# A change to a kernel

A Trainium2 kernel in raw Bass. Each change is traced through the code before it is run; then its result is given, and at the end why.

## The inputs

From the reference program:

~~~python
D_MODEL = 1024
BATCH = 1
SEQ = 512
DEPTH = 2
HEAD_DIM = 64
D_CONV = 512
D_LRU = 512
N_CONV_GROUPS = D_CONV // HEAD_DIM
N_LRU_HEADS = D_LRU // HEAD_DIM
D_MIX = D_CONV + D_LRU
D_IN = 3 * D_CONV + 2 * D_LRU
CONV_A_WIDTH = 3
CONV_B_WIDTH = 4
LRU_C = 8.0
D_FF = 3072
N_EXPERTS = 8
TOP_K = 2
D_FF_EXPERT = 3584
MOE_BLOCK = 128
N_DENSE = (DEPTH + 1) // 2
N_MOE = DEPTH // 2
EPS = 1e-6
kernel_name = "hymba_conv_rglru_moe_trunk"
_drawn_inputs = setup_inputs
def setup_inputs(seed: int = 0) -> dict:
    key = jax.random.key(seed)
    ks = jax.random.split(key, 24)
    f32 = jnp.float32
    def nrm(k, shape, fan_in):
        return jax.random.normal(k, shape, f32) * (fan_in ** -0.5)
    def gain(k, shape):
        return 1.0 + 0.05 * jax.random.normal(k, shape, f32)
    def small(k, shape):
        return 0.02 * jax.random.normal(k, shape, f32)
    u = jax.random.uniform(ks[10], (DEPTH, D_LRU), f32, 0.9, 0.999)
    s_root = u ** (1.0 / LRU_C)
    lam = jnp.log(s_root) - jnp.log1p(-s_root)
    return {
        "x": jax.random.normal(ks[0], (BATCH, SEQ, D_MODEL), f32),
        "norm_mix_g": gain(ks[1], (DEPTH, D_MODEL)),
        "w_in": nrm(ks[2], (DEPTH, D_MODEL, D_IN), D_MODEL),
        "conv_a_w": nrm(ks[3], (DEPTH, CONV_A_WIDTH, D_CONV), CONV_A_WIDTH),
        "conv_a_b": small(ks[4], (DEPTH, D_CONV)),
        "conv_b_w": nrm(ks[5], (DEPTH, CONV_B_WIDTH, D_LRU), CONV_B_WIDTH),
        "conv_b_b": small(ks[6], (DEPTH, D_LRU)),
        "lru_w_r": nrm(ks[7], (DEPTH, N_LRU_HEADS, HEAD_DIM, HEAD_DIM), HEAD_DIM),
        "lru_b_r": small(ks[8], (DEPTH, D_LRU)),
        "lru_w_i": nrm(ks[9], (DEPTH, N_LRU_HEADS, HEAD_DIM, HEAD_DIM), HEAD_DIM),
        "lru_b_i": small(ks[11], (DEPTH, D_LRU)),
        "lru_lambda": lam,
        "mix_out_g": gain(ks[12], (DEPTH, D_MIX)),
        "w_out": nrm(ks[13], (DEPTH, D_MIX, D_MODEL), D_MIX),
        "norm_ffn_g": gain(ks[14], (DEPTH, D_MODEL)),
        "ffn_w1": nrm(ks[15], (N_DENSE, D_MODEL, D_FF), D_MODEL),
        "ffn_w3": nrm(ks[16], (N_DENSE, D_MODEL, D_FF), D_MODEL),
        "ffn_w2": nrm(ks[17], (N_DENSE, D_FF, D_MODEL), D_FF),
        "router_w": nrm(ks[18], (N_MOE, D_MODEL, N_EXPERTS), D_MODEL),
        "expert_w1": nrm(ks[19], (N_MOE, N_EXPERTS, D_MODEL, D_FF_EXPERT), D_MODEL),
        "expert_w3": nrm(ks[20], (N_MOE, N_EXPERTS, D_MODEL, D_FF_EXPERT), D_MODEL),
        "expert_w2": nrm(ks[21], (N_MOE, N_EXPERTS, D_FF_EXPERT, D_MODEL), D_FF_EXPERT),
        "final_g": gain(ks[22], (D_MODEL,)),
    }
def setup_inputs(seed=0):
    import zlib
    import numpy as np
    out = dict(_drawn_inputs(seed))
    spreads = {}
    factors = {'lru_b_r': 4.31, 'lru_b_i': 5.647}
    for name, (base, spread) in spreads.items():
        noise = np.random.default_rng([zlib.crc32(name.encode()), seed]).standard_normal(out[name].shape)
        drawn = base * np.exp(spread * noise) if base else spread * noise
        out[name] = __import__('jax').numpy.asarray(drawn.astype(out[name].dtype))
    for name, factor in factors.items():
        out[name] = (out[name] * factor).astype(out[name].dtype)
    return out
~~~

## The kernel

This version passes the check below. Parts that the changes do not touch are left out, as marked.

~~~python
from contextlib import ExitStack
import concourse.bass as bass
from concourse import mybir
P = 128
F32 = mybir.dt.float32
F32R = mybir.dt.float32r
U32 = mybir.dt.uint32
I32 = mybir.dt.int32
ALU = mybir.AluOpType
ACT = mybir.ActivationFunctionType
AX = mybir.AxisListType.X
D = 1024
T = 512
KD = D // P
# ... lines 15 to 18 left out
E = 8
EPS = 1e-6
RAW, CONV = 3, 6
UNIT = 2048
MIX_UNITS = 14
SECTIONS = (3, 4, 2, 0, 1)
OUT_ORDER = (0, 2, 3, 1)
# ... lines 26 to 32 stand in the diff
F0 = 2
FFN_BASE = MIX_UNITS
MIX1_BASE = FFN_BASE + 2 * 3 * FFN_G
# ... lines 36 to 42 stand in the diff
                  lru_w_i, lru_b_i, lru_lambda, mix_out_g, w_out, norm_ffn_g, ffn_w1, ffn_w3, ffn_w2,
                  router_w, expert_w1, expert_w3, expert_w2, final_g, out):
    with ExitStack() as ctx:
# ... lines 46 to 49 left out
        raw = sb("raw", [P, RAW, UNIT], F32)
        whi = sb("whi", [P, CONV, UNIT], F32R)
        wlo = sb("wlo", [P, CONV, UNIT], F32R)
        XN = sb("XN", [P, 2, KD, T], F32R)
        RES = sb("RES", [P, TB, D], F32)
        OV = sb("OV", [P, 8192], F32)
        hid = sb("hid", [P, 2, 2 * HALF], F32R)
        ident = sb("ident", [P, P], F32)
# ... lines 58 to 62 left out
        RW = sb("RW", [P, KD, 2 * E], F32R)
# ... lines 64 to 70 left out
        sizes = sb("sizes", [1, E], I32)
        table = sb("table", [1, 8], I32)
        PS = ctx.enter_context(nc.psum_tensor("PS", [P, 8, 512], F32))
        mhalf, eps1, tiny, warm = (small[:, i:i + 1] for i in range(4))
        Y = OV[:, 0:4096].rearrange("p (t n) -> p t n", t=KD)
        xc = OV[:, 4096:5120].rearrange("p (c n) -> p c n", c=2)
        sq = OV[:, 5632:6656].rearrange("p (c n) -> p c n", c=2)
        tT, tq, tS, tu = (OV[:, 5120 + 512 * i:5632 + 512 * i] for i in range(4))
        BD = OV[:, 7168:8192].rearrange("p (g j n) -> p g j n", g=2, j=JT)
        xt = OV[:, 0:2048].rearrange("p (b n) -> p b n", b=2)
# ... lines 81 to 91 stand in the diff
        eio = r3[15]
        vec = rt[14]
        m1, i1, m2, i2, gd, zero8 = (vec[:, a:b] for a, b in ((0, 4), (4, 8), (8, 12), (12, 16), (16, 20), (24, 32)))
        extra, cum, cumx, cbase = (rt[12][:, 8 * i:8 * i + 8] for i in range(4))
        pre = OV[:, 6848:6888]
# ... lines 97 to 102 stand in the diff
        names = """x0 x1 x2 x3 raw00 raw01 raw10 raw11 raw20 raw21 prm_in bd_in gB0_in gB_in gF_in rw_in
          const_ok bd_zero step prm_T prm_ok lam_exp sp_ok rw_hi rw_ok warm_up
          ss_done mean_done rs_done xt_done xT_done xhi_done xlo_done x_stored
# ... lines 106 to 111 stand in the diff
        s = {n: sem(n) for n in names}
        def lanes(v):
# ... lines 114 to 117 left out
        e1_v, e3_v, e2_v = (w[0].rearrange("e (k p) n -> p e k n", p=P) for w in (expert_w1, expert_w3, expert_w2))
# ... lines 119 to 126 left out
        def mix_gate(eng, l, i):
            if i >= CONV:
                eng.wait_ge(s["z_done"], 10 * l + i - CONV + 1)
            elif l > 0:
                for n in ("w1_done", "w3_done", "w2_done"):
# ... lines 132 to 152 stand in the diff
            with eng.Fori(0, MORE) as j:
                with eng.If(j < n_more):
                    visit(j + E, *args)
                with eng.Else():
                    eng.nop()
        block = ctx.enter_context(nc.Block())
        @block.sync
        def _(sp):
            def load(u0, du, src, parts):
                for h in range(2):
                    if not (isinstance(du, int) and u0 + du < RAW):
                        sp.wait_ge(s["lo_done"], du * 2 + (2 * (u0 - RAW) + h + 1))
                    sp.dma_start(raw[:, u0 % RAW, half(h)].rearrange("p (a b) -> p a b", a=parts // 2),
                                 src[:, h * parts // 2:(h + 1) * parts // 2, :]).then_inc(s[f"raw{u0 % RAW}{h}"], 16)
            for b in range(TB):
                sp.dma_start(RES[:, b, :], x[0, b * P:(b + 1) * P, :]).then_inc(s[f"x{b}"], 16)
            sp.wait_ge(s["prm_in"], 128)
            def mixer_units(l):
# ... lines 171 to 173 left out
                for i, o in enumerate(OUT_ORDER):
                    load(base_of[l] + 10 + i, 0, wout_v[l][:, 2 * o:2 * o + 2, :], 2)
            def group(u0, du, g, a1, a3, a2):
# ... lines 177 to 187 stand in the diff
                    group(FFN_BASE, h * (3 * FFN_G) + g * 3, g, lambda c: w1_v[:, :, c], lambda c: w3_v[:, :, c],
# ... lines 189 to 208 stand in the diff
            sp.wait_ge(s["out_done"], 16 * TB)
        @block.scalar
        def _(act):
# ... lines 212 to 221 left out
            act.dma_start(gB, norm_mix_g[0].partition_broadcast(P)).then_inc(s["gB0_in"], 16)
# ... lines 223 to 228 stand in the diff
                    act.wait_ge(s[f"raw{r}{h}"], q * 16 + 16 * (u0 // RAW + 1))
                    act.activation(whi[:, u0 % CONV, half(h)], raw[:, r, half(h)],
                                   ACT.Copy).then_inc(s["hi_done"], 1)
# ... lines 232 to 316 left out
            def hidden(u0, du, q, f0, df, n):
                def ahead(i, k):
                    unit, h = (3 * i + k) // 2, (3 * i + k) % 2
                    group_gate(act, unit % 3, f0 + 2 + 2 * (unit // 3), df)
                    split(u0 + unit, du, q, (h,))
                for i in range(4):
                    b, f = i % 2, f0 + i
                    act.wait_ge(s["w1_done"], df + (f + 1))
                    act.activation(c1[:, b, 0:n], PS[:, b, n:2 * n], ACT.Copy).then_inc(s["c1_done"], 1)
                    ahead(i, 0)
                    act.wait_ge(s["s1_done"], df + (f + 1))
                    act.activation(sl[:, b, 0:n], s1[:, b, 0:n], ACT.Silu).then_inc(s["sl_done"], 1)
                    act.wait_ge(s["w3_done"], df + (f + 1))
                    act.activation(c3[:, b, 0:n], PS[:, 2 + b, n:2 * n], ACT.Copy).then_inc(s["c3_done"], 1)
                    ahead(i, 1)
                    act.wait_ge(s["hm_done"], df + (f + 1))
                    act.wait_ge(s["w2_done"], df + (f - 1))
# ... lines 334 to 359 stand in the diff
                norm(2 * l, (lambda b: (s[f"x{b}"], 16)) if l == 0 else (lambda b: (s["y_evac"], 4)))
                for i in range(2 if l == 0 else 3, CONV):
                    mix_split(l, i)
                if l == 0:
                    act.wait_ge(s["rw_in"], 16)
                    act.activation(RW[:, :, 0:E], praw, ACT.Copy).then_inc(s["rw_hi"], 1)
# ... lines 366 to 369 left out
                nxt = (FFN_BASE, MOE_BASE)[l]
                for i in range(2):
# ... lines 372 to 378 stand in the diff
                        with act.Fori(0, FFN_G // 2) as g:
                            hidden(FFN_BASE + 3 + h * 3 * FFN_G, g * 6, g * 2, F0 + h * 2 * FFN_G, g * 4, HALF)
            act.wait_ge(s["log_done"], 1)
            act.activation(r3[0], PS[:, 0, 0:64].rearrange("p (b e) -> p b e", b=TB)[:, :, E:2 * E],
                           ACT.Copy).then_inc(s["log_sb"], 1)
            act.wait_ge(s["gd_ok"], 1)
            act.activation(gates[:, 1, :], gd, ACT.Exp).then_inc(s["gate_exp"], 1)
# ... lines 386 to 393 stand in the diff
        @block.vector
# ... lines 395 to 400 stand in the diff
                ins.then_inc(s["step"], 1)
                dve.wait_ge(s["step"], steps[0])
            def split(u0, du, halves=(0, 1)):
                w = u0 % CONV
                for h in halves:
                    dve.wait_ge(s["hi_done"], du * 2 + (2 * u0 + h + 1))
                    dve.tensor_tensor(wlo[:, w, half(h)], raw[:, u0 % RAW, half(h)], whi[:, w, half(h)].bitcast(F32),
                                      ALU.subtract).then_inc(s["lo_done"], 1)
# ... lines 409 to 442 left out
            def conv(dst, src, w, bias, width, last):
                step(dve.tensor_scalar(dst, src, prm[:, w(width - 1):w(width - 1) + 1], prm[:, bias:bias + 1],
                                       ALU.mult, ALU.add))
                for back in range(1, width):
                    c = w(width - 1 - back)
                    ins = dve.scalar_tensor_tensor(dst[:, back:T], src[:, 0:T - back], prm[:, c:c + 1],
# ... lines 449 to 479 left out
            def mixer(l):
                for jj in range(2):
# ... lines 482 to 498 left out
                    for c in range(2):
                        j = 2 * jj + c
                        ins = dve.tensor_tensor(tu, Y[:, j, :], PS[:, bank(5 * jj + 3) + c, :], ALU.mult)
# ... lines 502 to 532 left out
            def hidden(u0, du, f0, df, n):
                def ahead(i, k):
                    unit, h = (3 * i + k) // 2, (3 * i + k) % 2
                    group_gate(dve, unit % 3, f0 + 2 + 2 * (unit // 3), df)
                    split(u0 + unit, du, (h,))
                for i in range(4):
                    b, f = i % 2, f0 + i
                    dve.wait_ge(s["c1_done"], df + (f + 1))
                    dve.tensor_tensor(s1[:, b, 0:n], PS[:, b, 0:n], c1[:, b, 0:n],
                                      ALU.add).then_inc(s["s1_done"], 1)
                    ahead(i, 0)
                    dve.wait_ge(s["c3_done"], df + (f + 1))
                    dve.tensor_tensor(hm[:, b, 0:n], PS[:, 2 + b, 0:n], c3[:, b, 0:n],
                                      ALU.add).then_inc(s["s3_done"], 1)
                    dve.wait_ge(s["s3_done"], df + (f + 1))
                    dve.wait_ge(s["sl_done"], df + (f + 1))
                    dve.tensor_tensor(hm[:, b, 0:n], hm[:, b, 0:n], sl[:, b, 0:n],
# ... lines 550 to 579 stand in the diff
                                  ALU.subtract).then_inc(s["rw_ok"], 1)
                step(dve.tensor_scalar(prm2[:, 0:16], prm[:, C_BR:C_BR + 16], 0.5, None, ALU.mult))
                step(dve.tensor_scalar(lamw[:, 16:24], lam, -2.0, 0.0, ALU.mult, ALU.max))
# ... lines 583 to 597 left out
            dve.scalar_tensor_tensor(lamw[:, 0:8], lam, -1.0, lam, ALU.mult, ALU.max).then_inc(s["prm_ok"], 1)
            for l in range(LAYERS):
# ... lines 600 to 604 left out
                mixer(l)
                nxt = (FFN_BASE, MOE_BASE)[l]
# ... lines 607 to 613 stand in the diff
                            hidden(FFN_BASE + 3 + h * 3 * FFN_G, g * 6, F0 + h * 2 * FFN_G, g * 4, HALF)
                        dve.wait_ge(s["w2_done"], F0 + (h + 1) * 2 * FFN_G)
                        for c in range(2):
                            r = RES[:, 2 * h + c, :].rearrange("p (a n) -> p a n", a=2)
                            dve.tensor_tensor(r, r, PS[:, 4 + 2 * c:6 + 2 * c, :],
                                              ALU.add).then_inc(s["y_evac"], 1)
# ... lines 620 to 641 left out
            for b in range(TB):
                ins = dve.tensor_tensor(pre3[:, b + 1, :], pre3[:, b, :], r3[10][:, b, :], ALU.add)
                if b < TB - 1:
                    step(ins)
            ins.then_inc(s["sel_ok"], 1)
            dve.wait_ge(s["sel_ok"], 1)
            dve.tensor_tensor(gd, m2, m1, ALU.subtract).then_inc(s["gd_ok"], 1)
            step(dve.memset(zero8, 0.0))
            step(dve.memset(yt[0:WIN - P, 1, :], 0.0))
            dve.wait_ge(s["pos_done"], 1)
            step(dve.tensor_copy(pos, PS[:, 1, 0:40]))
# ... lines 653 to 660 stand in the diff
            for d in range(2, DEEP + 1):
                step(dve.scalar_tensor_tensor(extra, count, float(WIN * d), extra, ALU.is_gt, ALU.add))
            step(dve.tensor_tensor_scan(cum, extra, zero8, 0.0, ALU.add, ALU.add))
# ... lines 664 to 676 left out
            for n, k in enumerate((k1, k2)):
                step(dve.tensor_tensor(eq, ad, k, ALU.mult))
                step(dve.tensor_reduce((i1, i2)[n], eq, AX, ALU.add))
                ins = dve.tensor_copy(addr[:, n, :], (i1, i2)[n])
# ... lines 681 to 692 left out
            dve.tensor_copy(table[:, :], ev[0:1, 0:8]).then_inc(s["table_ok"], 1)
            dve.wait_ge(s["gate_exp"], 1)
            step(dve.tensor_scalar(gates[:, 0, :], gates[:, 1, :], 1.0, None, ALU.add))
# ... lines 696 to 703 stand in the diff
                if b < TB:
                    g1, g2 = (raw[:, b % RAW, D * i:D * i + D] for i in range(2))
# ... lines 706 to 717 left out
        def _(pool):
# ... lines 719 to 805 left out
            def held(semaphore, value):
                pool.wait_ge(semaphore, value)
# ... lines 808 to 814 stand in the diff
                held(s["idx_ok"], 1 if first else v + 1)
                for n, (a, b) in enumerate(blocks):
                    pool.indirect_dma_start(gath[0:b - a, n, :], None, x_tok[:, :],
                                            bass.IndirectOffsetOnAxis(idx[0:b - a, n:n + 1], 0)
                                            ).then_inc(s["gath_in"], 16)
            def visit(i):
                gather(i + 1)
                held(s["y_evac"], i * 2 + 6)
                for n, (a, b) in enumerate(blocks):
                    pool.dma_start(y_v[a:b, bass.ds(i, 1), :].rearrange("s v n -> s (v n)"),
                                   yt[0:b - a, n, :]).then_inc(s["y_stored"], 16)
                held(s["y_stored"], i * 32 + 48)
                held(s["gath_in"], i * 32 + 64)
# ... lines 828 to 832 left out
            for b in range(TB):
                if b >= RAW:
                    pool.wait_ge(s["fin_acc"], b - RAW + 1)
# ... lines 836 to 841 left out
        @block.tensor
# ... lines 843 to 848 stand in the diff
                n = q * TB + b
                if b >= 2:
# ... lines 851 to 853 left out
                elif q == 2:
                    pe.wait_ge(s["y_evac"], 4)
# ... lines 856 to 860 left out
                for k in range(KD):
                    ins = pe.transpose(PS[:, 4 + 2 * (b % 2) + k // 4, (k % 4) * P:(k % 4 + 1) * P],
                                       xt[:, b % 2, k * P:(k + 1) * P], ident[:, :])
                ins.then_inc(s["xT_done"], 1)
            def z_tile(l, i, c):
                w = (base_of[l] + i) % CONV
                o = PS[:, bank(i) + c, :]
                for k in range(KD):
# ... lines 869 to 871 left out
                    ins = mm(o, wlo[:, w, a], XN[:, 0, k, :], False, k == KD - 1)
# ... lines 873 to 895 left out
            def stat(l, p):
# ... lines 897 to 899 left out
                for c in range(2):
                    ins = mm(PS[:, 6 + c, :], groups[:, :], sq[:, c, :], True, True)
                ins.then_inc(s["stat_done"], 1)
            def mixer(l):
# ... lines 904 to 918 left out
                for b, places in ((0, range(6)), (1, range(6)), (0, (6, 7)), (1, (6, 7)), (2, range(8)), (3, range(8))):
# ... lines 920 to 927 left out
                    for pos in places:
# ... lines 929 to 935 left out
                        for xs, ws in ((0, whi), (0, wlo), (1, whi)):
                            for h in range(2):
                                a = (pos % 2) * D + h * 512
                                ins = mm(PS[:, 2 * (b % 2) + h, :], XN[:, xs, t, cols], ws[:, w, a:a + 512],
# ... lines 940 to 946 left out
            def up(u0, du, f0, df, t, n, xo):
                b = t % 2
                for part, done, free in ((0, "w1_done", "s1_done"), (1, "w3_done", "s3_done")):
# ... lines 950 to 953 left out
                    bk = 2 * part + b
                    w = u % CONV
                    for k in range(KD):
                        a = slice(k * 256 + b * P, k * 256 + b * P + P)
                        mm(PS[:, bk, 0:2 * n], whi[:, w, a], XN[:, :, k, xo:xo + n], k == 0, False)
                        ins = mm(PS[:, bk, 0:n], wlo[:, w, a], XN[:, 0, k, xo:xo + n], False, k == KD - 1)
                    ins.then_inc(s[done], 1)
            def down(u0, du, f0, df, t, blocks, first, last):
                b = t % 2
                u = u0 + 3 * (t // 2) + 2
                if b == 0:
                    pe.wait_ge(s["lo_done"], du * 2 + 2 * (u + 1))
# ... lines 966 to 978 stand in the diff
                            ins = mm(PS[:, 4 + 2 * n + h, :], hid[:, b, xs * HALF + lo:xs * HALF + hi], ws[:, w, a:a + 512],
                                     first and xs == 0 and ws is whi, last and xs == 1)
                ins.then_inc(s["w2_done"], 1)
            def channel_mixer(u0, du, f0, df, tiles, n, xo, free, between=None, early=None):
                blocks = ((0, P), (P, n)) if n > P else ((0, P),)
                up(u0, du, f0, df, 0, n, xo)
                if early:
                    early()
                up(u0, du, f0, df, 1, n, xo)
                if early:
                    pe.wait_ge(s["xlo_done"], 8)
                if free is not None:
                    pe.wait_ge(s["y_evac"], free)
                down(u0, du, f0, df, 0, blocks, True, False)
                loops = (tiles - 4) // 4
                with pe.Fori(0, loops) as it:
                    for d in range(2, 6):
                        up(u0, it * 6 + du, f0, it * 4 + df, d, n, xo)
                        down(u0, it * 6 + du, f0, it * 4 + df, d - 1, blocks, False, False)
                for t in range(4 * loops + 2, tiles):
                    up(u0, du, f0, df, t, n, xo)
                    down(u0, du, f0, df, t - 1, blocks, False, False)
                if between:
                    between()
# ... lines 1003 to 1019 stand in the diff
            mixer(0)
# ... lines 1021 to 1029 left out
            for b in range(TB):
                c = 2 * E * b
                for k in range(KD):
                    mm(PS[:, 0, c:c + 2 * E], XN[:, 0, k, b * P:(b + 1) * P], RW[:, k, :], k == 0, False)
                    ins = mm(PS[:, 0, c:c + E], XN[:, 1, k, b * P:(b + 1) * P], RW[:, k, 0:E], False, k == KD - 1)
            ins.then_inc(s["log_done"], 1)
            pe.wait_ge(s["sel_ok"], 1)
            mm(PS[:, 1, 0:32], tri[:, :], rt[10], True, False)
# ... lines 1038 to 1045 stand in the diff
def kernel(**inputs):
    import numpy as np
# ... lines 1048 to 1059 left out
~~~

## The check

Each version is built for the chip and then run in the instruction-level simulator with its race detector on. The run must end, and the outputs must be finite and agree with the reference within bounds. A version can fail by a data race, a semaphore race, a deadlock, NaN or inf, wrong values, a read of memory that it has not written, or a refusal by the build. The simulator fills memory that was never written with NaN and refuses most reads of bytes that still belong to an earlier tile.

## Change 1, to the kernel above

~~~diff
--- before.py
+++ after.py
@@ -26,7 +26,11 @@
 FFN_G, MOE_G = 3072 // 256, 3584 // 256
 HALF = T // 2
 WIN = 192
-SIZES = (128, 160, WIN)
+EXT = WIN - P
+GROUP = 512
+GROUPS = 3584 // GROUP
+UNITS = 6 * GROUPS
+LEAD = 5
 MORE = (2 * T - 1) // WIN
 DEEP = (T - 1) // WIN
 VIS = E + MORE + 1
@@ -36,7 +40,8 @@
 MOE_BASE = MIX1_BASE + MIX_UNITS
 MOE_F = F0 + 2 * 2 * FFN_G
 BIG = 3.0e38
-assert WIN - P <= P // 2
+assert EXT <= P // 2
+assert UNITS % CONV == 0 and CONV % RAW == 0 and CONV == 6
 C_CAW, C_CAB, C_CBW, C_CBB, C_BR, C_BI, C_LAM, C_MG, C_END = 0, 24, 32, 64, 72, 80, 88, 96, 112
 C_HBR, C_HBI, C_SP2 = 0, 8, 16
 def build_program(nc, x, norm_mix_g, w_in, conv_a_w, conv_a_b, conv_b_w, conv_b_b, lru_w_r, lru_b_r,
@@ -81,11 +86,15 @@
         junk = OV[:, 2048:4096].rearrange("p (b n) -> p b n", b=2)
         gB = OV[:, 4096:5120]
         prow = OV[:, 5120:5248]
+        XF = XN.rearrange("p a k n -> p (a k n)")
+        XH, XL, XE = (XF[:, D * i:D * i + D].rearrange("p (k n) -> p k n", n=P) for i in range(3))
+        hidH, hidL, hidE = (XF[:, 3 * D + GROUP * i:3 * D + GROUP * i + GROUP] for i in range(3))
+        hidE3 = hidE.rearrange("p (t n) -> p t n", n=P)
         c1, s1, sl, c3, hm = (OV[:, 512 * i:512 * i + 512].rearrange("p (b n) -> p b n", b=2) for i in range(5))
         gath = OV[:, 2560:4608].rearrange("p (b n) -> p b n", b=2)
         yt = OV[:, 4608:6656].rearrange("p (b n) -> p b n", b=2)
         c1c = OV[:, 0:2048].rearrange("p (b n) -> p b n", b=2)
-        ylo = OV[0:WIN - P, 0:1024].rearrange("p (a n) -> p a n", a=2)
+        sA, hM, sE, hE, tE = (OV[:, GROUP * i:GROUP * i + GROUP] for i in range(5))
         gF = OV[:, 7168:8192]
         rt = [OV[:, 6656 + 32 * i:6688 + 32 * i] for i in range(16)]
         r3 = [v.rearrange("p (b e) -> p b e", b=TB) for v in rt]
@@ -97,6 +106,8 @@
         pos = OV[:, 6912:6952]
         lamw = OV[:, 6656:6784]
         praw = OV[:, 5248:5312].rearrange("p (k e) -> p k e", k=KD)
+        e_T = PS[:, 2:4, :].rearrange("p a (k n) -> p (a k) n", n=P)
+        h_T = PS[:, 3, :].rearrange("p (t n) -> p t n", n=P)
         x_tok = nc.dram_tensor("x_tok", [T, D], F32)
         y_rows = nc.dram_tensor("y_rows", [VIS * WIN, D], F32)
         l_rows = nc.dram_tensor("l_rows", [WIN * VIS, 1], U32)
@@ -106,6 +117,7 @@
           hi_done lo_done z_done xc_ready gr_used gc_used xa_used gate_done tr_done ti_done T_done S_done
           yout_done sq_done stat_done rt_done yn_done yhi_done ylo_done wout_done res_done
           w1_done w3_done w2_done c1_done s1_done sl_done c3_done s3_done hm_done hh_done hl_done
+          unit_used a_free h_done T_ready hid_hi hid_ok e_up e_sum e_gate e_lin
           y_part y_evac gath_in gT_done ghi_done glo_done y_stored
           log_done log_sb gd_ok gate_exp sel_ok pos_done addr_ok list_zero zero_out list_out lists_in idx_ok turns sizes_ok table_ok
           stream_end fin0 fin1 fin2 fin3 fin_acc fin_ready out_done""".split()
@@ -132,21 +144,16 @@
                     eng.wait_ge(s[n], MOE_F)
         def group_gate(eng, part, f, df):
             eng.wait_ge(s[("w1_done", "w3_done", "w2_done")[part]], df + (f - 2))
-        def hid_lo(n):
-            if n == HALF:
-                return ((HALF, 0, n),)
-            return ((HALF, 0, P),) + (((n, P, n),) if n > P else ())
+        def unit_free(eng, du, n):
+            eng.wait_ge(s["unit_used"], du + (n + 1))
         def first_windows(eng, visit):
             eng.wait_ge(s["sizes_ok"], 1)
             with eng.Fori(0, E) as v:
-                c = eng.value_load(sizes[0:1, bass.ds(v, 1)], min_val=0, max_val=len(SIZES) - 1)
+                c = eng.value_load(sizes[0:1, bass.ds(v, 1)], min_val=0, max_val=1)
                 with eng.If(c < 1):
-                    visit(v, SIZES[0])
+                    visit(v, False)
                 with eng.Else():
-                    with eng.If(c < 2):
-                        visit(v, SIZES[1])
-                    with eng.Else():
-                        visit(v, SIZES[2])
+                    visit(v, True)
         def further_windows(eng, visit, *args):
             eng.wait_ge(s["table_ok"], 1)
             n_more = eng.value_load(table[0:1, 7:8], min_val=0, max_val=MORE)
@@ -177,11 +184,24 @@
                 load(u0, du, a1(bass.ds(g * 256, 256)), KD)
                 load(u0 + 1, du, a3(bass.ds(g * 256, 256)), KD)
                 load(u0 + 2, du, a2(bass.ds(g * 2, 2)), 2)
-            def expert_group(e, g, du):
-                def of(v, a, b):
-                    return v[:, bass.ds(e, 1), a, b].rearrange("p e k n -> p (e k) n")
-                group(MOE_BASE, du, g, lambda c: of(e1_v, slice(0, KD), c), lambda c: of(e3_v, slice(0, KD), c),
-                      lambda k: of(e2_v, k, slice(0, D)))
+            def expert(i, e):
+                def up_units(v, n0, g, du):
+                    for q in range(2):
+                        load(MOE_BASE + n0 + q, du,
+                             v[:, bass.ds(e, 1), 4 * q:4 * q + 4, bass.ds(g * GROUP, GROUP)]
+                             .rearrange("p e k n -> p (e k) n"), 4)
+                def down_units(n0, g, du):
+                    for q in range(2):
+                        load(MOE_BASE + n0 + q, du,
+                             e2_v[:, bass.ds(e, 1), bass.ds(g * 4 + 2 * q, 2), :]
+                             .rearrange("p e k n -> p (e k) n"), 2)
+                up_units(e1_v, 0, 0, i * UNITS)
+                up_units(e3_v, 2, 0, i * UNITS)
+                with sp.Fori(1, GROUPS) as g:
+                    up_units(e1_v, -2, g, i * UNITS + g * 6)
+                    up_units(e3_v, 0, g, i * UNITS + g * 6)
+                    down_units(2, g - 1, i * UNITS + g * 6)
+                down_units(UNITS - 2, GROUPS - 1, i * UNITS)
             mixer_units(0)
             with sp.Fori(0, 2) as h:
                 with sp.Fori(0, FFN_G) as g:
@@ -189,20 +209,19 @@
                           lambda k: w2_v[:, k, :])
             mixer_units(1)
             with sp.Fori(0, E) as v:
-                with sp.Fori(0, MOE_G) as g:
-                    expert_group(v, g, v * (3 * MOE_G) + g * 3)
+                expert(v, v)
             sp.wait_ge(s["table_ok"], 1)
             n_more = sp.value_load(table[0:1, 7:8], min_val=0, max_val=MORE)
-            expert_group(sp.value_load(table[0:1, 0:1], min_val=0, max_val=E - 1), 0, E * 3 * MOE_G)
             with sp.Fori(0, MORE) as j:
                 with sp.If(j < n_more):
-                    e = sp.value_load(table[0:1, bass.ds(j, 1)], min_val=0, max_val=E - 1)
-                    with sp.Fori(1, MOE_G) as g:
-                        expert_group(e, g, j * (3 * MOE_G) + g * 3 + E * 3 * MOE_G)
-                    after = sp.value_load(table[0:1, bass.ds(j + 1, 1)], min_val=0, max_val=E - 1)
-                    expert_group(after, 0, j * (3 * MOE_G) + (E + 1) * 3 * MOE_G)
+                    expert(j + E, sp.value_load(table[0:1, bass.ds(j, 1)], min_val=0, max_val=E - 1))
                 with sp.Else():
                     sp.nop()
+            for n in range(LEAD):
+                u = MOE_BASE + E * UNITS + n
+                for h in range(2):
+                    sp.wait_ge(s["lo_done"], n_more * (2 * UNITS) + (2 * (u - RAW) + h + 1))
+                    sp.sem_inc(s[f"raw{u % RAW}{h}"], 16)
             for b in range(TB):
                 sp.wait_ge(s["fin_ready"], b + 1)
                 sp.dma_start(out[0, b * P:(b + 1) * P, :], RES[:, b, :]).then_inc(s["out_done"], 16)
@@ -223,6 +242,7 @@
             act.dma_start(praw, router_w[0].rearrange("(k p) e -> p k e", p=P)).then_inc(s["rw_in"], 16)
             for n in ("c1_done", "sl_done", "c3_done", "hh_done"):
                 act.sem_inc(s[n], F0)
+            act.sem_inc(s["a_free"], 1)
             def split(u0, du, q, halves=(0, 1)):
                 r = u0 % RAW
                 for h in halves:
@@ -334,26 +354,76 @@
                     act.activation(hid[:, b, 0:n], hm[:, b, 0:n], ACT.Copy).then_inc(s["hh_done"], 1)
                     ahead(i, 2)
             def x_split(i):
-                act.wait_ge(s["gT_done"], i + 1)
-                for b in range(4):
-                    act.activation(XN[:, 0, 2 * b:2 * b + 2, 0:WIN],
-                                   PS[:, b, 0:2 * WIN].rearrange("p (k n) -> p k n", k=2),
+                act.wait_ge(s["gT_done"], i * 2 + 1)
+                for b in range(2):
+                    act.activation(XH[:, 4 * b:4 * b + 4, :], PS[:, b, :].rearrange("p (k n) -> p k n", n=P),
                                    ACT.Copy).then_inc(s["ghi_done"], 1)
-            def visit(i, n):
-                act.wait_ge(s["y_evac"], i * 2 + 4)
-                with act.Fori(0, MOE_G // 2) as g:
-                    hidden(MOE_BASE + 3, i * (3 * MOE_G) + g * 6, i * MOE_G + g * 2, MOE_F,
-                           i * (2 * MOE_G) + g * 4, n)
+            def x_split_ext(i):
+                act.wait_ge(s["gT_done"], i * 2 + 2)
+                act.activation(XE[:, :, 0:EXT], e_T[:, :, 0:EXT], ACT.Copy).then_inc(s["ghi_done"], 1)
+            def m_split(i, g, *ns):
+                du = i * UNITS + g * 6
+                for n in ns:
+                    unit_free(act, du, n)
+                    split(MOE_BASE + n, du, i * (UNITS // RAW) + g * 2)
+            def silu(i, g, n, ext):
+                t = i * GROUPS + g
+                act.wait_ge(s["unit_used"], i * UNITS + g * 6 + (CONV + n))
+                act.wait_ge(s["h_done"], t + 1)
+                if ext:
+                    act.activation(tE[0:EXT], PS[EXT:2 * EXT, 1, :], ACT.Copy).then_inc(s["e_up"], 1)
+                ins = act.activation(sA, PS[:, 0, :], ACT.Silu)
+                if ext:
+                    act.wait_ge(s["e_sum"], t + 1)
+                    ins = act.activation(sE[0:EXT], sE[0:EXT], ACT.Silu)
+                ins.then_inc(s["a_free"], 1)
+            def gate_ext(i, g, n):
+                act.wait_ge(s["unit_used"], i * UNITS + g * 6 + (CONV + n))
+                act.activation(tE[0:EXT], PS[EXT:2 * EXT, 3, :], ACT.Copy).then_inc(s["e_gate"], 1)
+            def hidden_hi(i, g, ext):
+                act.wait_ge(s["T_ready"], i * GROUPS + g + 1)
+                ins = act.activation(hidH, PS[:, 2, :], ACT.Copy)
+                if ext:
+                    ins = act.activation(hidE3[:, :, 0:EXT], h_T[:, :, 0:EXT], ACT.Copy)
+                ins.then_inc(s["hid_hi"], 1)
+            def visit(i, ext):
+                silu(i, 0, 2, ext)
+                m_split(i, 0, 5, 6)
+                if ext:
+                    gate_ext(i, 0, 4)
+                hidden_hi(i, 0, ext)
+                m_split(i, 0, 7, 8)
+                with act.Fori(1, GROUPS - 1) as g:
+                    silu(i, g, 0, ext)
+                    m_split(i, g, 3, 4)
+                    if ext:
+                        gate_ext(i, g, 2)
+                    m_split(i, g, 5, 6)
+                    hidden_hi(i, g, ext)
+                    m_split(i, g, 7, 8)
+                g = GROUPS - 1
+                silu(i, g, 0, ext)
+                m_split(i, g, 3, 4)
+                if ext:
+                    gate_ext(i, g, 2)
+                m_split(i, g, 5)
+                hidden_hi(i, g, ext)
                 x_split(i + 1)
-                act.wait_ge(s["w2_done"], i * (2 * MOE_G) + (MOE_F + 2 * MOE_G))
-                if n > P:
-                    m = n - P
-                    act.activation(ylo[0:m], PS[m:2 * m, 6:8, :], ACT.Copy).then_inc(s["y_part"], 1)
+                m_split(i, g, 6, 7, 8)
+                if not ext:
+                    for n in ("e_up", "e_gate"):
+                        act.sem_inc(s[n], GROUPS)
+                act.wait_ge(s["unit_used"], i * UNITS + (CONV + UNITS))
+                act.wait_ge(s["y_stored"], i * 32 + 16)
+                if ext:
+                    act.activation(yt[0:EXT, 1, :].rearrange("p (a n) -> p a n", a=2), PS[EXT:2 * EXT, 6:8, :],
+                                   ACT.Copy).then_inc(s["y_part"], 1)
                 else:
                     act.sem_inc(s["y_part"], 1)
-                act.wait_ge(s["y_stored"], i * 32 + 16)
                 act.activation(yt[:, 0, :].rearrange("p (a n) -> p a n", a=2), PS[:, 4:6, :],
                                ACT.Copy).then_inc(s["y_evac"], 1)
+                x_split_ext(i + 1)
+                m_split(i, g, 9, 10)
             for l in range(LAYERS):
                 if l:
                     act.wait_ge(s["zero_out"], 1)
@@ -372,7 +442,8 @@
                     split(nxt + i, 0, 0)
                 norm(2 * l + 1, lambda b: (s["res_done"], l * TB + b + 1))
                 act.wait_ge(s["wout_done"], TB * (l + 1))
-                split(nxt + 2, 0, 0)
+                for i in range(2, 3 if l == 0 else LEAD):
+                    split(nxt + i, 0, 0)
                 if l == 0:
                     act.activation(warm, mhalf, ACT.Silu).then_inc(s["warm_up"], 1)
                     for h in range(2):
@@ -386,8 +457,9 @@
             act.wait_ge(s["warm_up"], 1)
             act.activation(warm, mhalf, ACT.Silu).then_inc(s["warm_up"], 1)
             x_split(0)
+            x_split_ext(0)
             first_windows(act, visit)
-            further_windows(act, visit, WIN)
+            further_windows(act, visit, True)
             for b in range(TB):
                 act.wait_ge(s["fin_acc"], b + 1)
                 squares(4 * TB + b, c1c[:, b % 2, :])
@@ -395,6 +467,8 @@
         def _(dve):
             for n in ("s1_done", "s3_done", "hm_done", "hl_done"):
                 dve.sem_inc(s[n], F0)
+            for n in ("h_done", "hid_ok"):
+                dve.sem_inc(s[n], 1)
             steps = [0]
             def step(ins):
                 steps[0] += 1
@@ -550,30 +624,82 @@
                                       ALU.mult).then_inc(s["hm_done"], 1)
                     ahead(i, 1)
                     dve.wait_ge(s["hh_done"], df + (f + 1))
-                    pieces = hid_lo(n)
-                    for to, lo, hi in pieces:
-                        ins = dve.tensor_tensor(hid[:, b, to:to + hi - lo], hm[:, b, lo:hi],
-                                                hid[:, b, lo:hi].bitcast(F32), ALU.subtract)
-                    ins.then_inc(s["hl_done"], 1)
+                    dve.tensor_tensor(hid[:, b, n:2 * n], hm[:, b, 0:n], hid[:, b, 0:n].bitcast(F32),
+                                      ALU.subtract).then_inc(s["hl_done"], 1)
                     ahead(i, 2)
             def x_split(i):
-                for b in range(4):
-                    dve.wait_ge(s["ghi_done"], i * 4 + (b + 1))
-                    dst = slice(2 * b, 2 * b + 2)
-                    dve.tensor_tensor(XN[:, 1, dst, 0:WIN], PS[:, b, 0:2 * WIN].rearrange("p (k n) -> p k n", k=2),
-                                      XN[:, 0, dst, 0:WIN].bitcast(F32), ALU.subtract).then_inc(s["glo_done"], 1)
-            def visit(i, n):
-                with dve.Fori(0, MOE_G // 2) as g:
-                    hidden(MOE_BASE + 3, i * (3 * MOE_G) + g * 6, MOE_F, i * (2 * MOE_G) + g * 4, n)
+                for b in range(2):
+                    dve.wait_ge(s["ghi_done"], i * 3 + (b + 1))
+                    k = slice(4 * b, 4 * b + 4)
+                    dve.tensor_tensor(XL[:, k, :], PS[:, b, :].rearrange("p (k n) -> p k n", n=P),
+                                      XH[:, k, :].bitcast(F32), ALU.subtract).then_inc(s["glo_done"], 1)
+            def x_split_ext(i):
+                dve.wait_ge(s["ghi_done"], i * 3 + 3)
+                dve.tensor_tensor(XE[:, :, EXT:2 * EXT], e_T[:, :, 0:EXT], XE[:, :, 0:EXT].bitcast(F32),
+                                  ALU.subtract).then_inc(s["glo_done"], 1)
+            def m_split(i, g, *ns):
+                du = i * UNITS + g * 6
+                for n in ns:
+                    unit_free(dve, du, n)
+                    split(MOE_BASE + n, du)
+            def up_ext(i, g):
+                t = i * GROUPS + g
+                dve.wait_ge(s["e_up"], t + 1)
+                dve.tensor_tensor(sE[0:EXT], PS[0:EXT, 1, :], tE[0:EXT], ALU.add).then_inc(s["e_sum"], 1)
+            def gated(i, g, n, ext):
+                t = i * GROUPS + g
+                dve.wait_ge(s["unit_used"], i * UNITS + g * 6 + (CONV + n))
+                dve.wait_ge(s["a_free"], t + 2)
+                ins = dve.tensor_tensor(hM, PS[:, 2, :], sA, ALU.mult)
+                if ext:
+                    dve.wait_ge(s["e_gate"], t + 1)
+                    dve.tensor_tensor(hE[0:EXT], PS[0:EXT, 3, :], tE[0:EXT], ALU.add).then_inc(s["e_lin"], 1)
+                    dve.wait_ge(s["e_lin"], t + 1)
+                    ins = dve.tensor_tensor(hE[0:EXT], hE[0:EXT], sE[0:EXT], ALU.mult)
+                ins.then_inc(s["h_done"], 1)
+            def hidden_lo(i, g, ext):
+                dve.wait_ge(s["hid_hi"], i * GROUPS + g + 1)
+                ins = dve.tensor_tensor(hidL, PS[:, 2, :], hidH.bitcast(F32), ALU.subtract)
+                if ext:
+                    ins = dve.tensor_tensor(hidE3[:, :, EXT:2 * EXT], h_T[:, :, 0:EXT],
+                                            hidE3[:, :, 0:EXT].bitcast(F32), ALU.subtract)
+                ins.then_inc(s["hid_ok"], 1)
+            def visit(i, ext):
+                if ext:
+                    up_ext(i, 0)
+                m_split(i, 0, 5, 6)
+                gated(i, 0, 4, ext)
+                hidden_lo(i, 0, ext)
+                m_split(i, 0, 7, 8)
+                with dve.Fori(1, GROUPS - 1) as g:
+                    if ext:
+                        up_ext(i, g)
+                    m_split(i, g, 3, 4)
+                    gated(i, g, 2, ext)
+                    m_split(i, g, 5, 6)
+                    hidden_lo(i, g, ext)
+                    m_split(i, g, 7, 8)
+                g = GROUPS - 1
+                if ext:
+                    up_ext(i, g)
+                m_split(i, g, 3, 4)
+                gated(i, g, 2, ext)
+                m_split(i, g, 5)
+                hidden_lo(i, g, ext)
                 x_split(i + 1)
+                m_split(i, g, 6, 7, 8)
+                if not ext:
+                    for n in ("e_sum", "e_lin"):
+                        dve.sem_inc(s[n], GROUPS)
                 dve.wait_ge(s["y_part"], i + 1)
-                if n > P:
-                    dve.wait_ge(s["y_stored"], i * 32 + 16)
-                    m = n - P
-                    dve.tensor_tensor(yt[0:m, 1, :].rearrange("p (a n) -> p a n", a=2), PS[0:m, 6:8, :],
-                                      ylo[0:m], ALU.add).then_inc(s["y_evac"], 1)
+                if ext:
+                    dve.tensor_tensor(yt[0:EXT, 1, :].rearrange("p (a n) -> p a n", a=2), PS[0:EXT, 6:8, :],
+                                      yt[0:EXT, 1, :].rearrange("p (a n) -> p a n", a=2),
+                                      ALU.add).then_inc(s["y_evac"], 1)
                 else:
                     dve.sem_inc(s["y_evac"], 1)
+                x_split_ext(i + 1)
+                m_split(i, g, 9, 10)
             def constants():
                 dve.wait_ge(s["rw_hi"], 1)
                 dve.tensor_tensor(RW[:, :, E:2 * E], praw, RW[:, :, 0:E].bitcast(F32),
@@ -607,7 +733,8 @@
                 for i in range(2):
                     split(nxt + i, 0)
                 norm(2 * l + 1, add_mixer(l))
-                split(nxt + 2, 0)
+                for i in range(2, 3 if l == 0 else LEAD):
+                    split(nxt + i, 0)
                 if l == 0:
                     for h in range(2):
                         with dve.Fori(0, FFN_G // 2) as g:
@@ -653,8 +780,7 @@
             rank = pos[:, 0:32].rearrange("p (b e) -> p b e", b=TB)
             count = pos[:, 32:40]
             wn, ad = r3[11], r3[13]
-            step(dve.tensor_scalar(cum, count, float(SIZES[0]), None, ALU.is_gt))
-            step(dve.scalar_tensor_tensor(cum, count, float(SIZES[1]), cum, ALU.is_gt, ALU.add))
+            step(dve.tensor_scalar(cum, count, float(P), None, ALU.is_gt))
             dve.tensor_copy(sizes[:, :], cum[0:1, :]).then_inc(s["sizes_ok"], 1)
             dve.wait_ge(s["sizes_ok"], 1)
             step(dve.tensor_scalar(extra, count, float(WIN), None, ALU.is_gt))
@@ -696,8 +822,11 @@
             step(dve.reciprocal(gates[:, 0, :], gates[:, 0, :]))
             step(dve.tensor_tensor(gates[:, 1, :], gates[:, 1, :], gates[:, 0, :], ALU.mult))
             x_split(0)
+            x_split_ext(0)
             first_windows(dve, visit)
-            further_windows(dve, visit, WIN)
+            further_windows(dve, visit, True)
+            n_more = dve.value_load(table[0:1, 7:8], min_val=0, max_val=MORE)
+            dve.wait_ge(s["lo_done"], n_more * (2 * UNITS) + 2 * (MOE_BASE + E * UNITS + LEAD))
             dve.sem_inc(s["stream_end"], 1)
             dve.wait_ge(s["gF_in"], 16)
             for b in range(TB + 1):
@@ -808,7 +937,7 @@
                 pool.sem_inc(s["turns"], 1)
             def gather(v, first=False):
                 if not first:
-                    held(s["gT_done"], v)
+                    held(s["gT_done"], v * 2)
                 pool.tensor_copy(idx[:, :], lists[:, :, 0] if first else
                                  lists[:, :, bass.ds(v, 1)].rearrange("p b one -> p (b one)")
                                  ).then_inc(s["idx_ok"], 1)
@@ -843,6 +972,7 @@
         def _(pe):
             for n in ("w1_done", "w3_done", "w2_done"):
                 pe.sem_inc(s[n], F0)
+            pe.sem_inc(s["unit_used"], CONV)
             def mm(out_, lhsT, rhs, start, stop):
                 return pe.matmul(out_, lhsT, rhs, start=start, stop=stop, skip_group_check=True)
             def x_T(q, b):
@@ -966,13 +1096,6 @@
                 pe.wait_ge(s["hl_done"], df + (f0 + t + 1))
                 w = u % CONV
                 for n, (lo, hi) in enumerate(blocks):
-                    if n and hi < 2 * P:
-                        for ws in (whi, wlo):
-                            for h in range(2):
-                                a = b * D + h * 512
-                                ins = mm(PS[0:2 * (hi - P), 6 + h, :], hid[:, b, P:2 * hi - P], ws[:, w, a:a + 512],
-                                         first and ws is whi, last and ws is wlo)
-                        continue
                     for xs, ws in ((0, whi), (0, wlo), (1, whi)):
                         for h in range(2):
                             a = b * D + h * 512
@@ -1003,17 +1126,88 @@
                 down(u0, du, f0, df, tiles - 1, blocks, False, True)
             def gT(i):
                 pe.wait_ge(s["gath_in"], i * 32 + 32)
-                pe.wait_ge(s["s1_done"], i * (2 * MOE_G) + MOE_F)
-                pe.wait_ge(s["s3_done"], i * (2 * MOE_G) + MOE_F)
+                pe.wait_ge(s["a_free"], i * GROUPS + 1)
                 for k in range(KD):
-                    for n, (a, b) in enumerate(((0, P), (P, WIN))):
-                        ins = pe.transpose(PS[:, k // 2, (k % 2) * WIN + a:(k % 2) * WIN + b],
-                                           gath[0:b - a, n, k * P:(k + 1) * P], ident[0:b - a, 0:b - a])
+                    ins = pe.transpose(PS[:, k // 4, (k % 4) * P:(k % 4 + 1) * P], gath[:, 0, k * P:(k + 1) * P],
+                                       ident[:, :])
                 ins.then_inc(s["gT_done"], 1)
-            def visit(i, n):
-                pe.wait_ge(s["glo_done"], i * 4 + 4)
-                channel_mixer(MOE_BASE, i * (3 * MOE_G), MOE_F, i * (2 * MOE_G), 2 * MOE_G, n, 0, i * 2 + 4,
-                              lambda: gT(i + 1))
+            def gT_ext(i):
+                pe.wait_ge(s["hid_ok"], i * GROUPS + 1)
+                for k in range(KD):
+                    ins = pe.transpose(PS[:, 2 + k // 4, (k % 4) * P:(k % 4 + 1) * P], gath[:, 1, k * P:(k + 1) * P],
+                                       ident[:, :])
+                ins.then_inc(s["gT_done"], 1)
+            def m_up(i, g, n0, part, ext, head=False):
+                bk = 2 * part
+                for q in range(2):
+                    u = MOE_BASE + n0 + q
+                    w = u % CONV
+                    for kk in range(4):
+                        if kk % 2 == 0:
+                            pe.wait_ge(s["lo_done"], i * (2 * UNITS) + g * 12 + (2 * u + kk // 2 + 1))
+                        k, a = 4 * q + kk, slice(kk * GROUP, (kk + 1) * GROUP)
+                        mm(PS[:, bk, :], XH[:, k, :], whi[:, w, a], k == 0, False)
+                        mm(PS[:, bk, :], XH[:, k, :], wlo[:, w, a], False, False)
+                        ins = mm(PS[:, bk, :], XL[:, k, :], whi[:, w, a], False, k == KD - 1)
+                    if ext:
+                        if head and q == 0:
+                            pe.wait_ge(s["glo_done"], i * 3 + 3)
+                        for kk in range(4):
+                            k, a = 4 * q + kk, slice(kk * GROUP, (kk + 1) * GROUP)
+                            mm(PS[:, bk + 1, :], XE[:, k, :], whi[:, w, a], k == 0, False)
+                            ins = mm(PS[:, bk + 1, :], XE[:, k, :], wlo[:, w, a], False, k == KD - 1)
+                    ins.then_inc(s["unit_used"], 1)
+            def m_down(i, g, n0, first, last, ext):
+                for q in range(2):
+                    u = MOE_BASE + n0 + q
+                    w = u % CONV
+                    for j in range(2):
+                        pe.wait_ge(s["lo_done"], i * (2 * UNITS) + g * 12 + (2 * u + j + 1))
+                        t = 2 * q + j
+                        ts = slice(t * P, (t + 1) * P)
+                        opens, closes = first and t == 0, last and t == 3
+                        for hs, ws in ((hidH, whi), (hidH, wlo), (hidL, whi)):
+                            for h in range(2):
+                                a = j * D + h * GROUP
+                                ins = mm(PS[:, 4 + h, :], hs[:, ts], ws[:, w, a:a + GROUP],
+                                         opens and hs is hidH and ws is whi, closes and hs is hidL)
+                        if ext:
+                            for ws in (whi, wlo):
+                                for h in range(2):
+                                    a = j * D + h * GROUP
+                                    ins = mm(PS[:, 6 + h, :], hidE[:, ts], ws[:, w, a:a + GROUP],
+                                             opens and ws is whi, closes and ws is wlo)
+                    ins.then_inc(s["unit_used"], 1)
+            def m_T(i, g, ext):
+                pe.wait_ge(s["h_done"], i * GROUPS + g + 2)
+                for t in range(4):
+                    ins = pe.transpose(PS[:, 2, t * P:(t + 1) * P], hM[:, t * P:(t + 1) * P], ident[:, :])
+                if ext:
+                    for t in range(4):
+                        ins = pe.transpose(PS[:, 3, t * P:(t + 1) * P], hE[:, t * P:(t + 1) * P], ident[:, :])
+                ins.then_inc(s["T_ready"], 1)
+            def m_group(i, g, ext, first):
+                pe.wait_ge(s["a_free"], i * GROUPS + g + 1)
+                m_up(i, g, -2, 0, ext)
+                pe.wait_ge(s["hid_ok"], i * GROUPS + g + 1)
+                m_up(i, g, 0, 1, ext)
+                if first:
+                    pe.wait_ge(s["y_evac"], i * 2 + 4)
+                m_down(i, g, 2, first, False, ext)
+                m_T(i, g, ext)
+            def visit(i, ext):
+                pe.wait_ge(s["glo_done"], i * 3 + 2)
+                m_up(i, 0, 0, 0, ext, True)
+                pe.wait_ge(s["glo_done"], i * 3 + 3)
+                m_up(i, 0, 2, 1, ext)
+                m_T(i, 0, ext)
+                m_group(i, 1, ext, True)
+                with pe.Fori(2, GROUPS) as g:
+                    m_group(i, g, ext, False)
+                gT(i + 1)
+                pe.wait_ge(s["hid_ok"], i * GROUPS + (GROUPS + 1))
+                m_down(i, 0, UNITS - 2, False, True, ext)
+                gT_ext(i + 1)
             pe.wait_ge(s["prm_in"], 128)
             pe.wait_ge(s["const_ok"], 1)
             pe.transpose(PS[:, 4, 0:C_END], prow[0:C_END, :], ident[0:C_END, 0:C_END]).then_inc(s["prm_T"], 1)
@@ -1038,8 +1232,9 @@
             mm(PS[:, 1, 0:32], ones[:, :], pre[:, 0:32], False, True)
             mm(PS[:, 1, 32:40], ones[:, :], pre[:, 32:40], True, True).then_inc(s["pos_done"], 1)
             gT(0)
+            gT_ext(0)
             first_windows(pe, visit)
-            further_windows(pe, visit, WIN)
+            further_windows(pe, visit, True)
 _INS = ["x", "norm_mix_g", "w_in", "conv_a_w", "conv_a_b", "conv_b_w", "conv_b_b", "lru_w_r", "lru_b_r",
         "lru_w_i", "lru_b_i", "lru_lambda", "mix_out_g", "w_out", "norm_ffn_g", "ffn_w1", "ffn_w3", "ffn_w2",
         "router_w", "expert_w1", "expert_w3", "expert_w2", "final_g"]
~~~

### Trace

1. Hunks in order.
- Constants: `SIZES` goes; `EXT`=64, `GROUP`=512, `GROUPS`=7, `UNITS`=42, `LEAD`=5 come. An assert is added.
- Views: XH, XL, XE, hidH, hidL, hidE over XN; sA, hM, sE, hE, tE over OV[0:2560]; `ylo` goes; e_T over banks 2-3, h_T over bank 3.
- Semaphores: unit_used, a_free, h_done, T_ready, hid_hi, hid_ok, e_up, e_sum, e_gate, e_lin.
- `hid_lo` goes, `unit_free` comes; first windows take a flag.
- SP: `expert` loads 42 units; the next-expert prefetch becomes increments of the raw semaphores.
- ACT and DVE: new `visit`, splits, gates, evacuation, `LEAD` presplits.
- DVE: `sizes` holds 0/1; a lo_done wait precedes `stream_end`.
- Pool: gather waits `v * 2`.
- PE: m_up, m_down, m_T, m_group, gT, gT_ext; `down` loses its narrow branch.

2. Unit numbering. FFN_BASE=14, MIX1_BASE=86, MOE_BASE=100. SP loads w1 as units 0,1 and w3 as 2,3. Each g in 1..6 then loads w1 at 6g-2,6g-1, w3 at 6g,6g+1, and w2 of group g-1 at 6g+2,6g+3; last come 40,41. PE consumes 0-3, then `m_up(-2)`, `m_up(0)`, `m_down(2)` per group, then `UNITS - 2`. Orders match. w2 rows (g-1)*4+2q+j match hidden tile t=2q+j. 42 divides by 6 and 3, so slots and raw places repeat each visit.

3. Do the splits cover every unit once? Presplit gives 0..4. Group 0 gives 5,6,7,8; g=1 gives 9..14; g=5 gives 33..38; g=6 gives 39,40,41, then 42,43,44 and 45,46. That is 42 per visit, ending five ahead. The raw wait uses q=14i+2g, which is du/3.

4. Slot reuse. `unit_free` waits unit_used >= du+n+1 with 6 preset, so unit N waits for N-6. PE increments in unit order. Presplits 100..104 replace mixer slots 94..98; units 102..104 follow `wout_done`, and 100, 101 keep the old path. Slots are safe.

5. Can the lookahead deadlock? At g, before silu, units through 6g+2 are split, enough for both ups (through 6g+1). Splits 6g+3,6g+4 need 6g-3,6g-2 used, already implied by silu's wait. Splits 6g+5,6g+6 need 6g-1,6g used; PE reaches 6g after hid_ok of g-1. m_down needs 6g+2,6g+3, present before hidden_hi waits for T_ready. Splits 6g+7,6g+8 need 6g+1,6g+2. At g=6, 42..44 need 36..38 and 45,46 need 39,40, all consumed without those splits. PE's gT(i+1) needs silu(6) and the gather, which Pool starts at gT_done >= 2i+2. No cycle appears.

6. Main semaphore values, t=7i+g. silu waits h_done>=t+1 (preset 1), so gated(t-1) has released sA; a_free becomes t+2. gated waits a_free>=t+2. m_T waits h_done>=t+2. T_ready and hid_hi reach t+1, hid_ok t+2. m_group(g+1) waits hid_ok>=t+2 before overwriting banks 2,3 and reading hid. The last m_down waits 7i+8, made by g=6. First trip t=0: silu waits unit_used>=8, exactly units 0,1; gated waits 10, units 0-3. At g=6 silu waits 42i+42, units through 35.

7. Does the ext path race on tE or sE? ACT writes tE, DVE consumes it (e_sum), ACT waits e_sum before the later gate_ext overwrites tE. silu(t+1) overwrites it after h_done t+2, whose instruction follows e_lin. DVE's next sE write follows gated(t), which waited for ACT's silu. In-place hE is guarded by e_lin. In visits without ext, e_up and e_gate are advanced 7 by ACT, e_sum and e_lin 7 by DVE, so the next ext thresholds hold.

8. PSUM conflicts. The Trainium skill's PSUM page makes two engines on one bank and quadrant an error, even reads. Bank 1: ACT reads partitions 64-127, then e_up, then DVE reads 0-63; PE returns only after a_free, which follows e_sum. Bank 3: ACT then DVE through e_gate. gated reads bank 2 while ACT reads bank 3. hidden_lo follows hid_hi. x_split staggers banks by ghi_done; counts 2+1 match `i * 3 + 3`. Banks 6,7 go ACT, y_part, DVE; `y_evac >= 2i+4` keeps PE out until both have finished.

9. Does `gT(0)` overwrite bank 0 or 1 before logits and pos are read? It waits gath_in, which needs idx_ok after the lists built from pos. The lists' exact chain is left out; that dependence was there before.

10. Memory never written? PE transposes hE on all 128 partitions though only 0-63 are written here. The bytes OV[1536:2048] were written on every partition by the dense layer's `c3` (then by xt's use as the norm output), so they are finite, and h_T is read only at 0:EXT. gath[64:128,1] is OV[3584:4608], covered by Y (0:4096) and gB (4096:5120, broadcast to 128 partitions), also finite; e_T is read at 0:EXT. The garbage columns feed nothing.

11. Arithmetic. XE holds hi in 0:64 and lo in 64:128, so one matmul yields both partition halves, over whi and wlo; their sum is complete. Start is k==0 with whi in each bank, stop k==7. m_down starts at t==0 in group 0 only and stops at the last t==3; `hs is hidH` compares the same objects. Output tokens by 512 is one bank. hM transposed gives ff by tokens, the right lhsT.

12. Buffer lifetimes. hidH of t is written after T_ready, which follows m_down(t-1) on PE; matmuls complete in program order by the TensorE page. hM of t+1 waits units used after m_T(t). XH of i+1 waits gT_done 2i+3, after all ups; XE waits 2i+4. XN fits: 3*1024+3*512=4608 of 8192. tE ends at 2560 where gath starts; yt starts at 4608. ACT waits y_stored before yt, and DVE inherits that by y_part; Pool stores at y_evac 2i+6.

13. Tail. The last visit splits 42..46 with no load. SP increments the raw semaphores five units times two after `lo_done` of the unit three back, so each preceding DMA has been consumed. DVE waits n_more*84 + 2*(100+336+5), the exact total, before `stream_end`; no split still reads raw. With n_more=0 the formula stays right.

14. Legality. In the new code each DVE instruction has at most one PSUM input; start partitions are 0 or 64; PSUM writes come from PE only. `XN.rearrange` on the object returned by the unseen `sb` is the one form not settled by printed lines. Dense `hidden` with n=256 writes n:2n, the same range as before; `down` never takes the removed branch at n=256.

15. Weighing. No certain or possible fault emerged. The riskiest new access is reuse of tE and banks 1/3 between ACT, DVE and PE in the ext path. Residual risk lies in unseen setup lines and in stale-row transposes. The forecast is a pass.

Verdict before the run: it passes the check (chance of passing: 82 in 100).

### Result

The version passed the check. It also gave the right result on a Trainium2 chip.

## Why change 1 passed

A near version failed with a data race:

~~~text
RaceCondition: Single-core race (core 0)
WRITE(raw) without proper synchronization with prior op READ(raw) which is DVE instruction #1642, but this WRITE is only synchronized with DVE instructions through #1640. The current op is SDMA packets on SWDGE queue 0 (qPoolDynamic) engines 0,1,2,3,4,5,6,7,8,9,10,11,12,13,14,15 (#66 on engine 0).
Prior Instruction I-3722 : DVE TensorTensor wait:S[hi_done]>=R[DVE_tmp_3719] out=[dt.float32r@wlo_set+2048:[[12288, 128], [1, 1024]]] in=[dt.float32@raw_set+2048:[[6144, 128], [1, 1024]], dt.float32@whi_set+2048:[[12288, 128], [1, 1024]]] op=AluOpType.subtract  update:S[lo_done]++1
[cut]
~~~

From that version to this one:

~~~diff
--- before.py
+++ after.py
@@ -826,4 +826,6 @@
             first_windows(dve, visit)
             further_windows(dve, visit, True)
+            n_more = dve.value_load(table[0:1, 7:8], min_val=0, max_val=MORE)
+            dve.wait_ge(s["lo_done"], n_more * (2 * UNITS) + 2 * (MOE_BASE + E * UNITS + LEAD))
             dve.sem_inc(s["stream_end"], 1)
             dve.wait_ge(s["gF_in"], 16)
~~~

The easiest place to break is the end of the expert stream. Splits run five units ahead, so the last visit's `m_split(i, g, 9, 10)` still reads `raw` after the final evacuation. For i=7 these are units 439 and 440.

The near version lacks the `lo_done` wait, so DVE goes straight from those subtractions to `dve.sem_inc(s["stream_end"], 1)`. The Trainium skill's PSUM page says that an increment on a sequencer instruction, not attached to the producing engine instruction, can fire while earlier work is in flight.

The message fits. The prior read starts at `raw_set+2048` with whi and wlo at offset 2048 and 1024 columns: raw slot 1, whi/wlo slot 1, half 0. Unit 439 has 439 mod 3 = 1 and 439 mod 6 = 1, so it is likely that unit (a further window adds 42 and keeps both residues). The writer is a `qPoolDynamic` DMA, likely the final stage loading `raw`. Its own `stream_end` wait is left out.

`dve.wait_ge(s["lo_done"], n_more * (2 * UNITS) + 2 * (MOE_BASE + E * UNITS + LEAD))` asks for 2*(100+336+5)=882 plus 84 per further window. That is every split of units 0 to 440, and each increment is attached to its subtraction. The rule comes from the skill page, and the message shows the unsynchronized read.

The trace in hindsight. The forecast was right. Step 13 decided it: it found the five extra units, the total 2*(100+336+5) and the wait ahead of `stream_end`. Its reason, that no split still reads `raw`, is the one the near version's race confirms. It did not say that a bare `sem_inc` gives no completion, and step 15 ranked tE and banks 1/3 as riskiest instead. Step 9 rested on the left-out list chain, and step 14 left `XN.rearrange` open. The result settles that the build accepts that form, and that the stale rows of hE and gath raised nothing in the check. The chip run gave the right result too.

To carry over. When a prefetching stream splits units past its last visit and a bare `sem_inc` then hands the staging buffer to a DMA, check that a wait on the readers' own completion semaphore, or an explicit drain of the reading engine before the `sem_inc`, covers the lookahead units and every further window.
